# A change to a kernel

A Trainium2 kernel in raw Bass. Each change is traced through the code before it is run; then its result is given, and at the end why.

## The inputs

From the reference program:

~~~python
D_MODEL = 1024
BATCH = 1
SEQ = 512
DEPTH = 2
N_A_LAYERS = DEPTH // 2
N_B_LAYERS = DEPTH - N_A_LAYERS
MLSTM_HEADS = 8
MLSTM_QK_DIM = D_MODEL // 2 // MLSTM_HEADS
MLSTM_V_DIM = D_MODEL // MLSTM_HEADS
MLSTM_CHUNK = 64
MLSTM_SPLITS = [MLSTM_HEADS * MLSTM_QK_DIM, MLSTM_HEADS * MLSTM_QK_DIM, MLSTM_HEADS * MLSTM_V_DIM,
                MLSTM_HEADS * MLSTM_V_DIM, MLSTM_HEADS, MLSTM_HEADS]
MLSTM_IN = sum(MLSTM_SPLITS)
FOX_HEADS = 16
FOX_HEAD_DIM = D_MODEL // FOX_HEADS
FOX_BLOCK = 128
D_FF = 2816
CONV_WIDTH = 3
EPS = 1e-6
GRID_W = 64
CTX_LEN = 256
CHUNK = 128
A_GROUPS = 4
A_W = D_MODEL // 2
A_GROUP_DIM = A_W // A_GROUPS
B_HEAD_DIM = 64
B_W = D_MODEL // 2
B_HEADS = B_W // B_HEAD_DIM
WIN_H = 8
WIN_W = 16
MIX_IN = 2 * A_W + 3 * B_W
MIX_OUT = A_W + B_W
CONV_K = 31
CONV_W = D_MODEL
FFN = 4 * D_MODEL
N_EVEN = (DEPTH + 1) // 2
N_ODD = DEPTH // 2
NEG = -1e30
_drawn_inputs = setup_inputs
def setup_inputs(seed=0):
    out = dict(first_inputs(seed))
    for name, value in second_inputs(seed + 1).items():
        if name != "x":
            out[name + "_2"] = value
    return out
def setup_inputs(seed=0):
    import zlib
    import numpy as np
    out = dict(_drawn_inputs(seed))
    spreads = {}
    factors = {'ctx_2': 7.063,
     'c_ctx_2': 3.069,
     'norm_g_2': 3.366,
     'ln_v_g_2': 8.0,
     'b_sp_2': 7.914,
     'rpb_2': 64.0,
     'b_pw1_2': 35.934,
     'b_dw_2': 26.412,
     'ln_c_g_2': 41.724,
     'ln_c_b_2': 64.0,
     'b_pw2_2': 64.0}
    for name, (base, spread) in spreads.items():
        noise = np.random.default_rng([zlib.crc32(name.encode()), seed]).standard_normal(out[name].shape)
        drawn = base * np.exp(spread * noise) if base else spread * noise
        out[name] = __import__('jax').numpy.asarray(drawn.astype(out[name].dtype))
    for name, factor in factors.items():
        out[name] = (out[name] * factor).astype(out[name].dtype)
    return out
~~~

## The kernel

This version passes the check below. Parts that the changes do not touch are left out, as marked.

~~~python
from contextlib import ExitStack
import concourse.bass as bass
from concourse import mybir
ALU = mybir.AluOpType
ACT = mybir.ActivationFunctionType
AX = mybir.AxisListType
F32 = mybir.dt.float32
F32R = mybir.dt.float32r
P = 128
T = 512
TB = T // P
D = 1024
DT = D // P
CTX = 256
EPS = 1e-6
LN_EXP = "natural_log_exp_and_others"
# ... lines 17 to 21 left out
KC = 4
GC = 256
# ... lines 24 to 26 left out
V_TAPS = CONV_K - PE_TAPS
def ds(a, n):
    return bass.ds(a, n)
# ... lines 30 to 35 left out
ROW = {}
# ... lines 37 to 42 left out
def vector_dmas():
# ... lines 44 to 48 left out
            m = min(count - n, P - r % P)
            found.append((name, n, r, m))
            n += m
# ... lines 52 to 57 stand in the diff
    stages = [(name, 1, 8) for name in MIX_STAGES] + [("m_out", 4, 8)]
    def ffn1(layer):
        for part, n in enumerate((8, 8, 6)):
            stages.append((f"f{layer}_up{part}", n, 8))
            stages.append((f"f{layer}_down{part}", 4, n))
    def ffn2(layer):
        for part in range(4):
# ... lines 65 to 71 stand in the diff
    ffn2(0)
    stages.extend([("p_1", 8, 8), ("p_2", 4, 8)])
    ffn2(1)
    plan, c, g = {}, 0, 0
    for name, n, k in stages:
        plan[name] = dict(name=name, groups=n, ktiles=k, chunk=c, group=g)
# ... lines 78 to 80 left out
FILLS = ["pre0", "mlstm", "ffn0", "kv", "pre1", "fox", "ffn1", "ctx", "even", "mix", "mlp0", "odd", "conf", "mlp1"]
FILL = {name: 8 * i for i, name in enumerate(FILLS)}
# ... lines 83 to 88 left out
def build(nc, a, out, consts):
    plan, chunks = linear_plan()
    with ExitStack() as ctx:
        arena = ctx.enter_context(nc.sbuf_tensor("arena", [P, 212736 // 4], F32))
        origin = 16512
        def at(name, offset, shape, dt=F32):
            return nc.alloc_sbuf_tensor_at(name, shape, dt, offset=origin + offset)
        def sem(name):
            return ctx.enter_context(nc.semaphore(name))
        K = 1024
        X = at("X", 0, [P, DT, T])
        Y = at("Y", 16 * K, [P, DT, T])
        H_hi = at("H_hi", 32 * K, [P, DT, T], F32R)
        H_lo = at("H_lo", 48 * K, [P, DT, T], F32R)
# ... lines 103 to 110 left out
        VT = at("VT", 184 * K + 512, [P, VBLOCKS * P])
        S = at("S", 188 * K, [P, 4, T])
        SQ = at("SQ", 196 * K, [P, 2, T])
        Dg = at("Dg", 200 * K, [P, TB, P])
        root = Dg[:].rearrange("p b n -> p (b n)")
        o = [202 * K]
        def small(name, shape, dt=F32):
            n = 4
            for s in shape[1:]:
                n *= s
            t = at(name, o[0], shape, dt)
            o[0] += -(-n // 32) * 32
            return t
        ident = small("ident", [P, P])
        mask_ts = small("mask_ts", [P, P])
        mask_st = small("mask_st", [P, P])
# ... lines 127 to 133 stand in the diff
        n3 = small("n3", [P, 8, 4])
        mx = small("mx", [P, 4, 4])
        rsum = small("rsum", [P, 4, 4])
        cs = small("cs", [P, 16])
        mods = [small(f"mod{layer}", [P, 48]) for layer in range(2)]
        cmod = small("cmod", [P, 16])
# ... lines 140 to 146 left out
        tok = small("tok", [P, 48])
# ... lines 148 to 157 left out
        o_tm = at("o_tm", 16 * K, [P, TB, D])
        mL = at("mL", 188 * K, [P, 2, 1280])
        mN = at("mN", 198 * K, [P, T])
        xK = at("xK", 112 * K, [P, DT, T])
        xV = at("xV", 128 * K, [P, TB, D])
# ... lines 163 to 171 stand in the diff
        g_tm = at("g_tm", 24 * K, [P, TB, 512])
        nK = at("nK", 112 * K, [P, 4, T])
        nV = at("nV", 120 * K, [P, TB, 512])
# ... lines 175 to 185 left out
        G = ctx.enter_context(nc.psum_tensor("G", [P, 4, 512], F32))
        M = ctx.enter_context(nc.psum_tensor("M", [P, 4, 512], F32))
# ... lines 188 to 190 left out
        chunk_used = sem("chunk_used")
        pair_read = [sem(f"pair_read{p}") for p in range(2)]
        h_ready = sem("h_ready")
        h_hi = sem("h_hi")
        h_lo = sem("h_lo")
# ... lines 196 to 207 left out
        mod_s = sem("mod_s")
# ... lines 209 to 225 left out
        hid_l = sem("hid_l")
        row_a = sem("row_a")
        row_d = sem("row_d")
# ... lines 229 to 235 stand in the diff
            sem(k) for k in ("rp_dma tb_t tb_r tb_b tb_mm tb_e ctx_dma ct_t ct_c wsp_dma sg_t sg_w sg_dg sg_bc sg_b "
# ... lines 237 to 244 stand in the diff
        vt = lambda name, t: VT[:, ROW[name] + t:ROW[name] + t + 1]
        def group_of(name, g):
            return plan[name]["group"] + g
        def wait_read(eng, name, g):
            n = group_of(name, g)
            eng.wait_ge(pair_read[n % 2], n // 2 + 1)
        def wait_all_read(eng, name):
            last = plan[name]["groups"] - 1
            wait_read(eng, name, last - 1)
            wait_read(eng, name, last)
        first_use = lambda name, g: group_of(name, g) // 2
        used_after = lambda name: 4 + 2 * group_of(name, plan[name]["groups"])
        ident4 = ident[:].unsqueeze(1).to_broadcast([P, TB, P])
        def h_ready_wait(eng, name, t):
            eng.wait_ge(h_ready, READY[name] + t + 1)
        def fill_act(act, name, ready, shift, after, n=T, after_upper=None, tiles=range(DT)):
            if after:
                act.wait_ge(chunk_used, after)
            for t in tiles:
                if t == KC and after_upper:
                    act.wait_ge(chunk_used, after_upper)
                h_ready_wait(act, name, t)
# ... lines 267 to 270 left out
                ins.then_inc(h_hi, 1)
        def fill_dve(dve, name, produce, shift, after, n=T, after_upper=None):
            def low(t):
                if t == KC and after_upper:
                    dve.wait_ge(chunk_used, after_upper)
                dve.wait_ge(h_hi, FILL[name] + t + 1)
# ... lines 277 to 291 left out
        def split_act(act, name, ready, src):
            for t in range(DT):
                ready(t)
                act.activation(H_hi[:, t, :], src[:, t, :], ACT.Copy).then_inc(h_hi, 1)
        def split_dve(dve, name, src):
            for t in range(DT):
                dve.wait_ge(h_hi, FILL[name] + t + 1)
                dve.tensor_tensor(H_lo[:, t, :], src[:, t, :], H_hi[:, t, :], ALU.subtract).then_inc(h_lo, 1)
# ... lines 300 to 339 left out
        def pre_dve(dve, name, src, gain, shift, after, blocks=TB):
# ... lines 341 to 368 left out
        def group_steps(eng, name, split, evacuate, spare=None):
# ... lines 370 to 381 left out
        def groups(eng, name, split, evacuate, spare=None):
            finish(group_steps(eng, name, split, evacuate, spare))
        def two(tile, g):
            return tile[:, ds(g * 2, 2), :]
# ... lines 386 to 427 left out
        def ffn1_dve(dve, link, layer, spare=None):
# ... lines 429 to 473 left out
        MOD_UNITS = [(layer, block, quarter) for layer in range(2) for block in range(12) for quarter in range(4)]
# ... lines 475 to 482 left out
        def modulation_steps(dve, link, layer):
            first = 48 * layer
            for n in range(first, first + 48):
                _, block, quarter = MOD_UNITS[n]
                sums = [(0, mod_acc)] + ([(8, ctx_acc)] if layer == 0 and block < 4 else [])
                cols = slice(block * 512, block * 512 + 512)
# ... lines 489 to 491 left out
                for i, (vec, acc) in enumerate(sums):
                    if i:
                        yield
                    for kk in range(2):
# ... lines 496 to 499 left out
                        else:
                            one = dve.scalar_tensor_tensor(acc[:, cols], w, c, acc[:, cols], ALU.mult, ALU.add)
# ... lines 502 to 504 left out
                        one.then_inc(mod_used, 1)
                yield
# ... lines 507 to 513 stand in the diff
            pool.wait_ge(setup_p, 3)
            for c in (0, 32):
                pool.dma_start(rp[:, c:c + 31], a["rpb_2"].rearrange("a h r c -> (a h r) c")).then_inc(rp_dma, 16)
# ... lines 517 to 520 left out
            pool.wait_ge(h_lo, FILL["even"] + 8)
# ... lines 522 to 524 left out
        def mod_columns(pe, layer, first, end):
            if first == 0:
                pe.wait_ge(mod_used, 48 * layer + 48)
            for j in range(first, end):
                src = mod_acc[:, j * P:j * P + P] if j < 48 else ctx_acc[:, (j - 48) * P:(j - 48) * P + P]
                mm = pe.matmul(M[:, 3, j:j + 1], src, ones[:, 0:1], start=(j == 0), stop=(j >= 47),
                               skip_group_check=True)
            if (layer, end) in ((0, 64), (1, 16), (1, 48)):
                mm.then_inc(mod_s, 1)
        def mod_first(dve, link, layer):
            dve.wait_ge(mod_s, layer + 1)
# ... lines 536 to 544 left out
        def mod_rest(dve, link, layer):
            dve.wait_ge(mod_s, 2 * layer + 1)
# ... lines 547 to 555 left out
        HP = 64
# ... lines 557 to 574 left out
            def row(h):
                if h:
                    pe.wait_ge(ml["p"], 4 * h - 1)
                pe.matmul(M[:, 0, :], ident[0:8, h:h + 1].to_broadcast([8, P]), root[0:8, :], start=True,
                          stop=True).then_inc(ml["bc"], 1)
# ... lines 580 to 595 left out
            def turn(t, bank):
                pe.wait_ge(ml["y"], t + 1)
                for b in range(TB):
                    mm = pe.transpose(bank[:, b * P:b * P + P], o_tm[:, b, t * P:t * P + P], ident[:])
                mm.then_inc(ml["t"], 1)
# ... lines 601 to 614 left out
            def woven():
                for name in MIX_WOVEN:
                    yield from linear_units(name, H_hi, H_lo, mode[name[2]], need=h0)
# ... lines 618 to 657 left out
                    def out(i, p, _):
                        act.activation(two(mQ, g), G[:, 2 * p:2 * p + 2, :], ACT.Copy,
                                       scale=0.125).then_inc(pair_read[p], 1)
                elif name[2] == "k":
                    def out(i, p, _):
                        act.activation(two(mK, g), G[:, 2 * p:2 * p + 2, :], ACT.Copy).then_inc(pair_read[p], 1)
                elif name[2] == "v":
                    def out(i, p, _):
                        if g == 0:
                            act.wait_ge(row_t, 1)
                        act.activation(mV[:, :, 2 * g:2 * g + 2, 0:P],
                                       tokens_out(p).rearrange("p b (h n) -> p b h n", h=2),
                                       ACT.Copy).then_inc(pair_read[p], 1)
                else:
                    def out(i, p, _):
                        act.activation(o_tm[:, :, g * GC:g * GC + GC], tokens_out(p),
                                       ACT.Sigmoid).then_inc(pair_read[p], 1)
                        if g:
                            act.preload_act_table_set(LN_EXP)
# ... lines 677 to 717 left out
            def woven():
                for name in MIX_WOVEN:
                    yield from evacuations(name)
# ... lines 721 to 739 left out
        def turned(t):
            return G[:, t % 4, :] if t < 6 else M[:, t - 6, :]
# ... lines 742 to 751 left out
        def mlstm_dve(dve, link, spare):
# ... lines 753 to 775 left out
            def masked(h):
                dve.wait_ge(ml["bc"], h + 1)
                if h:
                    dve.wait_ge(ml["e"], 4 * h)
                dve.tensor_tensor(mN[:].rearrange("p (b n) -> p b n", b=4),
                                  mask_st[:].unsqueeze(1).to_broadcast([P, TB, P]),
                                  M[:, 0, :].rearrange("p (b n) -> p b n", b=4), ALU.subtract).then_inc(ml["n1"], 1)
# ... lines 783 to 789 left out
            def denominators(h):
# ... lines 791 to 799 left out
                dve.scalar_tensor_tensor(n2[:, h, :], n1[:, h, :], EPS * P, stat[:, h, 0:4], ALU.mult,
                                         ALU.add).then_inc(ml["z"], 1)
            def output(h):
                dve.wait_ge(ml["f"], 2 * h + 2)
                wait_read(dve, f"m_o{h // 2}", 0)
                for b in range(TB):
                    y = o_tm[:, b, h * P:h * P + P]
                    one = dve.scalar_tensor_tensor(y, M[:, 2 + b // 2, (b % 2) * (P + 1):(b % 2) * (P + 1) + P],
                                                   n3[:, h, b:b + 1], y, ALU.mult, ALU.mult)
                one.then_inc(ml["y"], 1)
            def woven():
                for name in MIX_WOVEN:
                    yield from lows(name)
            work = woven()
            for h in range(8):
# ... lines 815 to 825 left out
                if h < 7:
                    next(work)
                output(h)
                if h < 4:
# ... lines 830 to 839 stand in the diff
        def skewed(pairs, body, tail):
            for i in range(pairs):
                body(i, i == 0, i == pairs - 1)
            tail()
        def soft_pe(pe, c):
            d, ctx_keys = c["d"], c is near
            def scores(h, e, b):
                hs = slice(HP * e, HP * e + HP)
# ... lines 848 to 858 left out
            def turn(h, b):
                pe.wait_ge(d["pt"], h * 4 + (b + (2 if ctx_keys else 1)))
                pe.wait_ge(d["p"], h * 4 + (b + 1))
                for s in range(6 if ctx_keys else b + 1):
                    bank = 2 + s // 4 if ctx_keys else 2 + b % 2
                    mm = pe.transpose(M[:, bank, (s % 4) * P:(s % 4) * P + P], c["Lg"][:, b, s * P:s * P + P],
                                      ident[:])
                mm.then_inc(d["t"], 1)
            def values(h, e):
                pe.wait_ge(d["pt"], h * 4 + 6)
# ... lines 869 to 875 left out
                mm.then_inc(d["o"], 1)
            def row(h):
                pe.wait_ge(d["n0"], h + 1)
                pe.wait_ge(d["dg"], h + 1)
                pe.matmul(M[:, 1, :], ones[:], Dg[:].rearrange("p b n -> p (b n)"), start=True,
                          stop=True).then_inc(d["bc"], 1)
# ... lines 882 to 935 left out
            def row(h, e):
                act.wait_ge(d["bc"], h + 2)
                act.activation(c["N0"][:, e, :], M[:, 1, :], ACT.Copy).then_inc(d["n0"], 1)
# ... lines 939 to 955 left out
        def soft_dve(dve, link, c, keys_queries, values_in, out_tile, first_tile):
# ... lines 957 to 972 left out
                        link(dve.tensor_tensor_reduce(lg[:, b, 0:n], G[:, b, 0:n], c["N0"][:, e, 0:n], -1.0, least,
                                                      ALU.add, ALU.min, mx[:, b, 0:1]))
                        dve.memset(tok[:, 36 + b:37 + b], 0.0)
                        least = mx[:, b, 0:1]
                    one = dve.tensor_tensor_reduce(lg[:, b, n:n + P], G[:, b, n:n + P], c["N1"][:, e, n:n + P], -1.0,
                                                   least, ALU.add, ALU.min, mx[:, b, 1:2])
                one.then_inc(d["m"], 1)
            def scaled(h, b):
                dve.wait_ge(d["e"], h * 4 + (b + 3))
                n = T + CTX if ctx_keys else (b + 1) * P
                if ctx_keys:
                    link(dve.tensor_scalar(rsum[:, b, 0:1], rsum[:, b, 0:1], rsum[:, b, 1:2], None, ALU.add))
                link(dve.reciprocal(rsum[:, b, 2:3], rsum[:, b, 0:1]))
                dve.tensor_scalar(lg[:, b, 0:n], lg[:, b, 0:n], rsum[:, b, 2:3], None, ALU.mult).then_inc(d["p"], 1)
# ... lines 987 to 990 left out
            def masked(h, e):
                dve.wait_ge(d["n0"], h + 2)
                link(dve.tensor_tensor(c["N1"][:, e, :].rearrange("p (b n) -> p b n", b=4),
                                       c["N0"][:, e, :].rearrange("p (b n) -> p b n", b=4),
                                       mask_ts[:].unsqueeze(1).to_broadcast([P, TB, P]), ALU.add))
            def biases(h):
                link(dve.tensor_copy(tb_head[:], tbias[:, ds(h, 1)].rearrange("p a x k -> p (a x k)")))
            def output(h, e, i):
                dve.wait_ge(d["o"], h + 3)
                out_tile(e, i).then_inc(d["y"], 1)
            def body(i, first, last):
                for e in range(2):
                    h = i * 2 + e
                    for b in range(TB):
# ... lines 1005 to 1016 left out
                        if b == 3 and e == 1 and not last:
                            dve.wait_ge(d["s"], i * 8 + 8)
                            keys_queries(i + 1).then_inc(d["stg"], 1)
                        if b == 3 and not (first and e == 0):
                            output(h + (-1), 1 - e, i if e else i + (-1))
                        if b == 3 and e == 0:
                            dve.wait_ge(d["o"], i * 2 + 2)
                            values_in(i).then_inc(d["stv"], 1)
# ... lines 1025 to 1031 left out
            else:
                diagonal(0)
            keys_queries(0).then_inc(d["stg"], 1)
# ... lines 1035 to 1083 stand in the diff
            load_stage("c_v", cols(w_in, 2048))
            load_stage("n_u", cols(w_in, 0))
            load_stage("n_g", cols(w_in, 512))
            load_stage("n_q", cols(w_in, 1024))
            load_stage("n_k", cols(w_in, 1536))
# ... lines 1089 to 1100 left out
            sp.dma_start(out_v, x_tm[:]).then_inc(done, 16)
            sp.wait_ge(done, 16)
        def bias_rows_pe(pe):
            pe.wait_ge(rp_dma, 32)
            pe.transpose(M[0:64, 2, 0:120], rp[:], ident[0:120, 0:120]).then_inc(tb_t, 1)
        def bias_pe(pe):
            pe.wait_ge(tb_r, 2)
            wait_all_read(pe, "c_v")
            for i in range(0, 2):
                for q in range(2):
                    pe.wait_ge(sel_dma[q], i * 16 + 16)
                    for r in range(4):
                        pe.wait_ge(tb_e, i * 8 + (4 * q + r + 1))
                        for k in range(4):
                            mm = pe.matmul(G[:, r, k * 112:k * 112 + 112],
# ... lines 1116 to 1118 left out
                        if r < 3:
                            mm.then_inc(tb_b, 1)
# ... lines 1121 to 1188 left out
            def keys_queries(i):
                for dst, src in ((Kt[:, 0:T], nK), (Kt[:, T:T + CTX], cK), (near["Qp"], nQ)):
                    one = dve.tensor_copy(dst, src[:, ds(i, 1), :].rearrange("p a n -> p (a n)"))
                return one
            def values_in(i):
                dve.tensor_copy(near["Vp"][:, 0:T].rearrange("p (b n) -> p b n", b=4), nV[:, :, ds(i * P, P)])
                return dve.tensor_copy(near["Vp"][:, T:T + CTX].rearrange("p (b n) -> p b n", b=2),
                                       cV[:, :, ds(i * P, P)])
            def out_tile(e, i):
                return dve.tensor_copy(Y[HP * e:HP * e + HP, ds(i + 4, 1), :].rearrange("p a n -> p (a n)"),
                                       M[0:HP, 0, :])
# ... lines 1200 to 1202 left out
        def add_to_x(dve, name, mod, first, behind=None, spare=None):
# ... lines 1204 to 1342 left out
        def plain(act, name, dst, src=None, func=ACT.Copy, scale=1.0, then=None):
            def evacuate(i, p, g):
                s = src(p) if src else G[:, 2 * p:2 * p + 2, :]
                act.activation(dst(g), s, func, scale=scale).then_inc(pair_read[p], 1)
                if then:
                    then(i, p, g)
            groups(act, name, split_hi, evacuate)
# ... lines 1350 to 1399 left out
            def low(t):
                dve.wait_ge(h_hi, FILL["conf"] + t + 1)
                dve.tensor_tensor(H_lo[:, t, :], Y[:, t, :], H_hi[:, t, :], ALU.subtract).then_inc(h_lo, 1)
# ... lines 1403 to 1421 left out
        def _(sp):
# ... lines 1423 to 1430 left out
            def load_chunk(src, j, n=KC):
# ... lines 1432 to 1435 left out
                else:
                    sp.dma_start(dst, src).then_inc(raw_landed[j], 32)
# ... lines 1438 to 1446 left out
            def cols(w, first):
                wv = w.rearrange("(k p) n -> p k n", p=P)
                return lambda g: wv[:, :, ds(g * GC + first, GC)]
            def pairs(w, first, half):
# ... lines 1451 to 1468 left out
            def ffn1(layer):
                for part, n in enumerate((8, 8, 6)):
                    load_stage(f"f{layer}_up{part}", pairs(a["ffn_w_up"][layer], 8 * P * part, FF1))
                    down = a["ffn_w_down"][layer][8 * P * part:8 * P * part + n * P, :]
                    load_stage(f"f{layer}_down{part}", cols(down, 0))
# ... lines 1474 to 1481 stand in the diff
        @block.gpsimd
        def _(pool):
            pool.memset(v_rows[:], 0.0).then_inc(setup_p, 1)
            pool.memset(ones[:], 1.0).then_inc(chunk_used, 4)
# ... lines 1486 to 1488 left out
            pool.wait_ge(chunk_used, used_after("s0_down3"))
# ... lines 1490 to 1497 left out
        def _(pe):
            def linear_units(name, hi, lo, mode="F", need=None, n=T, behind=None):
                st = plan[name]
                for g in range(st["groups"]):
                    gg = group_of(name, g)
                    p = gg % 2
                    if first_use(name, g):
                        pe.wait_ge(pair_read[p], first_use(name, g))
# ... lines 1506 to 1546 left out
            def linear(name, hi, lo, mode="F", need=None, n=T, behind=None):
                finish(linear_units(name, hi, lo, mode, need, n, behind))
            def from_h(fill):
                return lambda t: pe.wait_ge(h_lo, FILL[fill] + t + 1)
# ... lines 1551 to 1592 left out
            for t in range(DT):
# ... lines 1594 to 1597 left out
                mm.then_inc(setup_t, 1)
# ... lines 1599 to 1601 left out
            def ctx_turns(g, p):
                pe.wait_ge(ctx_dma, 16)
                for t in (2 * g, 2 * g + 1):
                    if t >= 2:
                        pe.wait_ge(ct_c, t - 1)
                    for b in range(2):
                        mm = pe.transpose(M[:, 2 + t % 2, b * P:b * P + P], ctx_tm[:, b, t * P:t * P + P], ident[:])
                    mm.then_inc(ct_t, 1)
# ... lines 1610 to 1612 left out
            def ffn1(layer):
                base = HIDDEN[f"f{layer}"]
                for part in range(3):
                    summed = set()
                    def need(t):
# ... lines 1618 to 1620 left out
                        pe.wait_ge(h_lo, FILL[f"ffn{layer}"] + t + 1)
                    linear(f"f{layer}_up{part}", H_hi, H_lo, need=need,
                           behind=ctx_squares if layer == 1 and part == 2 else None)
                    behind = (None, ctx_turns if layer == 1 else None, squares_behind(f"fpost{layer}"))[part]
                    linear(f"f{layer}_down{part}", hid_hi, hid_lo,
                           need=lambda t, part=part: pe.wait_ge(hid_l, base + 8 * part + t + 2), behind=behind)
            ffn1(0)
            mod_columns(pe, 0, 0, 20)
            norm("kv", between=lambda t: mod_columns(pe, 0, 20 + 3 * t, 23 + 3 * t))
            mod_columns(pe, 0, 44, 64)
            linear("kv_v", H_hi, H_lo, "T", need=from_h("kv"))
            pe.wait_ge(g_lo, 2)
# ... lines 1633 to 1642 stand in the diff
        def _(act):
            act.wait_ge(c_dma, 80)
            act.wait_ge(lo_done, 4)
            act.wait_ge(setup_t, 1)
            act.activation(VT[:], G[:, 0:2, :].rearrange("p a n -> p (a n)")[:, 0:VBLOCKS * P],
                           ACT.Copy).then_inc(setup_c, 1)
            act.wait_ge(setup_c, 1)
            act.activation(cs[:], VT[:, ROW["c_2"]:ROW["c_2"] + 16], ACT.Sigmoid).then_inc(cs_ready, 1)
# ... lines 1651 to 1654 left out
            norm_act(act, "pre0", X, lambda t: act.wait_ge(x_ready, t + 1))
# ... lines 1656 to 1665 left out
            norm_act(act, "kv", X, x_from("fpost0"))
            act.wait_ge(g_zero, 1)
            act.dma_start(gate_w[1][0][:], a["kv_w"].rearrange("(k p) n -> p k n", p=P)[:, :, 2048:2064],
                          allow_slow_non_contiguous=True).then_inc(g_dma, 16)
# ... lines 1670 to 1681 stand in the diff
            unscaled_act(act, "ffn1", "post1", 1, used_after("x_out"))
            ffn1_act(act, 1)
            norm_act(act, "fpost1", None, None)
            second_act(act)
        @block.vector
        def _(dve):
            link = Chain(dve, chain_d)
            for n, (s, v) in enumerate(TOKENS):
                dve.memset(tok[:, 8 + n:9 + n], 0.0).then_inc(s, v)
            dve.wait_ge(c_dma, 80)
            for t in range(DT):
                dve.wait_ge(setup_t, t + 2)
                dve.tensor_copy(X[:, t, :], M[:, 2 + t % 2, :]).then_inc(x_ready, 1)
# ... lines 1695 to 1712 left out
            residual_dve(dve, "fpost0", lambda t: vt("norm_ffn_post", t))
            dve.wait_ge(x_ready, RESIDS["fpost0"] + 8)
            dve.memset(tok[:, 6:7], 0.0).then_inc(g_zero, 1)
            pre_dve(dve, "kv", X, lambda t: vt("kv_norm", t), None, used_after("f0_up2"))
            gate_weights_dve(dve, 1)
# ... lines 1718 to 1729 stand in the diff
                         lambda t: unscaled_dve(dve, "ffn1", 1, t - 2) if t >= 2 else None)
            unscaled_dve(dve, "ffn1", 1, 6)
            unscaled_dve(dve, "ffn1", 1, 7)
            ffn1_dve(dve, link, 1)
            lows = group_steps(dve, "c_k", split_lo, None)
# ... lines 1735 to 1738 left out
def finish(steps):
    for _ in steps:
        pass
class Chain:
# ... lines 1743 to 1751 left out
    def wait(self, behind):
        self.engine.wait_ge(self.semaphore, self.n - behind)
# ... lines 1754 to 1787 left out
~~~

## The check

Each version is built for the chip and then run in the instruction-level simulator with its race detector on. The run must end, and the outputs must be finite and agree with the reference within bounds. A version can fail by a data race, a semaphore race, a deadlock, NaN or inf, wrong values, a read of memory that it has not written, or a refusal by the build. The simulator fills memory that was never written with NaN and refuses most reads of bytes that still belong to an earlier tile.

## Change 1, to the kernel above

~~~diff
--- before.py
+++ after.py
@@ -52,6 +52,8 @@
     return found
 VECTOR_DMAS = len(vector_dmas())
 MIX_STAGES = ["m_q0", "m_k0", "m_v0", "m_o0", "m_v1", "m_o1", "m_q1", "m_k1", "m_v2", "m_o2", "m_v3", "m_o3"]
+FOX_STAGES = ["x_q0", "x_g0", "x_q1", "x_g1", "x_q2", "x_g2", "x_q3", "x_g3"]
+FOX_HEADS = 16
 MIX_FIRST, MIX_WOVEN = MIX_STAGES[:6], MIX_STAGES[6:]
 WOVEN_UNITS = [4, 4, 4, 4, 3, 3, 2, 0]
 def linear_plan():
@@ -65,7 +67,7 @@
             stages.append((f"s{layer}_up{part}", 4, 8))
             stages.append((f"s{layer}_down{part}", 4, 8))
     ffn1(0)
-    stages.extend([("kv_v", 4, 8), ("kv_k", 4, 8), ("x_q", 4, 8), ("x_g", 4, 8), ("x_out", 4, 8)])
+    stages.extend([("kv_v", 4, 8), ("kv_k", 4, 8)] + [(name, 1, 8) for name in FOX_STAGES] + [("x_out", 4, 8)])
     ffn1(1)
     stages.extend([("c_k", 2, 8), ("c_v", 2, 8), ("n_u", 2, 8), ("n_g", 2, 8), ("n_q", 2, 8), ("n_k", 2, 8),
                    ("n_v", 2, 8), ("n_out", 4, 8)])
@@ -127,7 +129,7 @@
         ones = small("ones", [P, P])
         eps = small("eps", [P, 1])
         gates_T = small("gates_T", [P, 3, TB, 8])
-        c_T = small("c_T", [P, TB, 16])
+        sel_x = small("sel_x", [16, 16], F32R)
         stat = small("stat", [P, 8, 8])
         n1 = small("n1", [P, 8, 4])
         n2 = small("n2", [P, 8, 4])
@@ -163,9 +165,12 @@
         xQ = at("xQ", 144 * K, [P, DT, T])
         att = at("att", 32 * K, [P, 8192])
         N0 = att[:, 2304:2816]
-        rows = att[:, 0:8192].rearrange("p (j n) -> p j n", n=T)
-        xPT0 = at("xPT0", 160 * K, [P, TB, T])
-        xPT1 = at("xPT1", 168 * K, [P, TB, T])
+        rows = at("rows", 144 * K, [P, 8, T])
+        xPT = [at(f"xPT{e}", (160 + 8 * e) * K, [P, TB, T]) for e in range(2)]
+        xN0 = at("xN0", 176 * K + 128, [P, 2, T])
+        xN1 = at("xN1", 180 * K + 128, [P, 2, T])
+        xL = at("xL", 188 * K, [P, TB, T])
+        x_row = at("x_row", 196 * K, [16, 2, T], F32R)
         ctx_tm = at("ctx_tm", 144 * K, [P, 2, D])
         ct = at("ct", 152 * K, [P, DT, CTX])
         ct_sq = at("ct_sq", 160 * K, [P, 2, CTX])
@@ -229,7 +234,7 @@
         row_t = sem("row_t")
         row_c = sem("row_c")
         ml = {k: sem(f"ml_{k}") for k in ("bc", "n1", "e", "s", "p", "num", "den", "ss", "z", "f", "y", "t")}
-        fx = {k: sem(f"fx_{k}") for k in ("stg", "dg", "bc", "n0", "s", "m", "e", "p", "t", "pt", "o", "y", "stv")}
+        fx = {k: sem(f"fx_{k}") for k in ("bc", "n0", "s", "m", "e", "p", "t", "pt", "o", "y")}
         na = {k: sem(f"na_{k}") for k in ("stg", "stv", "s", "m", "e", "p", "t", "pt", "o", "y")}
         (rp_dma, tb_t, tb_r, tb_b, tb_mm, tb_e, ctx_dma, ct_t, ct_c, wsp_dma, sg_t, sg_w, sg_dg, sg_bc, sg_b, sg_v,
          sg_r, sg_n, sg_m, glu_a, cv_d, cv_s, cv_m, cv_t, cv_y, cv_w, cv_pe, cv_v, fin_t, fin_m, fin_c) = [
@@ -237,8 +242,7 @@
                              "sg_v sg_r sg_n sg_m glu_a cv_d cv_s cv_m cv_t cv_y cv_w cv_pe cv_v fin_t fin_m "
                              "fin_c").split()]
         TOKENS = [(hid_l, 1), (tb_mm, 2), (tb_e, 4), (cv_pe, 2), (cv_d, 2)]
-        TOKENS += [(fx[k], 1) for k in ("n0", "bc")]
-        for d in (fx, na):
+        for d in (na,):
             TOKENS += [(d["t"], 4), (d["m"], 4), (d["pt"], 2), (d["e"], 2), (d["o"], 2), (d["y"], 1)]
         done = sem("done")
         block = ctx.enter_context(nc.Block())
@@ -507,7 +511,7 @@
         def pool_mod(pool):
             pool.wait_ge(h_lo, FILL["pre0"] + 8)
             mod_loads(pool, 0, 48)
-            pool.wait_ge(fx["y"], 17)
+            pool.wait_ge(fx["y"], FOX_HEADS)
             pool.dma_start(ctx_tm[:], a["ctx_2"].rearrange("a (b p) d -> p (a b) d", p=P)).then_inc(ctx_dma, 16)
             pool.wait_ge(chunk_used, used_after("f1_down2"))
             pool.memset(rp[:], NEG).then_inc(setup_p, 1)
@@ -830,10 +834,6 @@
                     next(work)
             finish(work)
             low_turned(dve, range(6, 8))
-        fox = dict(d=fx, pairs=8, Kp=att[:, 0:512], Qp=att[:, 512:1024],
-                   Vp=att[:, 1024:1536], N0=att[:, 1536:2560].rearrange("p (e n) -> p e n", e=2),
-                   N1=att[:, 2560:3584].rearrange("p (e n) -> p e n", e=2),
-                   Lg=att[:, 3584:5632].rearrange("p (q n) -> p q n", q=4), PT=(xPT0, xPT1))
         near = dict(d=na, pairs=4, Kp=att[:, 0:768], Qp=att[:, 768:1280], Vp=att[:, 1280:2048],
                     Lg=att[:, 2048:5120].rearrange("p (q n) -> p q n", q=4),
                     PT=(att[:, 5120:8192].rearrange("p (s n) -> p s n", s=6), nPT1))
@@ -1035,49 +1035,275 @@
             if not ctx_keys:
                 masked(0, 0)
             skewed(c["pairs"], body, tail)
-        def fox_pe(pe):
-            pe.wait_ge(row_c, 4)
-            for b in range(TB):
-                mm = pe.transpose(M[:, 3, b * 16:b * 16 + 16], rows[0:16, 4, b * P:b * P + P], ident[0:16, 0:16])
-            mm.then_inc(row_t, 1)
-            wait_all_read(pe, "x_g")
-            soft_pe(pe, fox)
+        def units_by(h, b):
+            return 2 + sum(1 for k in range(26) if (k // 2, 2 * (k % 2)) <= (h, b)) if (h, b) >= (0, 0) else 2
+        def evacuated_by(h, b, each):
+            done = units_by(*divmod(4 * h + b, 4))
+            return sum((done >= 4 * m + 2) + (each - 1) * (done >= 4 * m + 4) for m in range(7))
+        def fox_pe(pe, linear, linear_units, from_h, squares_behind):
+            def scores(h, b):
+                n, hs = 4 * h + b, slice(HP * (h % 2), HP * (h % 2) + HP)
+                if b == 0 and h % 4 == 0:
+                    wait_read(pe, f"x_q{h // 4}", 0)
+                if n >= 2:
+                    pe.wait_ge(fx["m"], n - 1)
+                pe.matmul(M[:, b % 2, 0:(b + 1) * P], xQ[hs, h // 2, b * P:b * P + P], xK[hs, h // 2, 0:(b + 1) * P],
+                          start=True, stop=True).then_inc(fx["s"], 1)
+            def turn(h, b):
+                n = 4 * h + b
+                if n:
+                    pe.wait_ge(fx["pt"], n)
+                pe.wait_ge(fx["p"], n + 1)
+                for s in range(b + 1):
+                    mm = pe.transpose(M[:, 2, s * P:s * P + P], xL[:, b, s * P:s * P + P], ident[:])
+                mm.then_inc(fx["t"], 1)
+            def values(h):
+                pe.wait_ge(fx["pt"], 4 * h + 4)
+                pe.wait_ge(fx["n0"], min(h + 3, FOX_HEADS))
+                if h:
+                    pe.wait_ge(fx["y"], h)
+                for s in range(TB):
+                    mm = pe.matmul(M[0:HP, 3, s * P:T], xV[:, s, HP * h:HP * h + HP], xPT[h % 2][:, s, s * P:T],
+                                   start=(s == 0), stop=(s == TB - 1), skip_group_check=True)
+                mm.then_inc(fx["o"], 1)
+            def row(h):
+                if h == 0:
+                    pe.wait_ge(row_c, 5)
+                elif h >= 3:
+                    pe.wait_ge(fx["y"], h - 2)
+                if h:
+                    pe.wait_ge(fx["n0"], h)
+                chosen = sel_x[:, h:h + 1].to_broadcast([16, P])
+                for part in range(2):
+                    mm = pe.matmul(M[:, 3, :], chosen, x_row[:, part, :], start=(part == 0), stop=(part == 1))
+                mm.then_inc(fx["bc"], 1)
+            linear("kv_k", H_hi, H_lo, need=from_h("kv"))
+            row(0)
+            linear("x_q0", H_hi, H_lo, need=from_h("pre1"))
+            def woven():
+                for name in FOX_STAGES[1:]:
+                    yield from linear_units(name, H_hi, H_lo, need=from_h("pre1"))
+            work = woven()
+            next(work)
+            wait_all_read(pe, "kv_k")
+            scores(0, 0)
+            next(work)
+            outs = linear_units("x_out", H_hi, H_lo, need=from_h("fox"), behind=squares_behind("post1"))
+            for h in range(FOX_HEADS):
+                for b in range(TB):
+                    if b < 3:
+                        scores(h, b + 1)
+                    elif h < FOX_HEADS - 1:
+                        scores(h + 1, 0)
+                    if b % 2 == 0 and h < 13:
+                        next(work)
+                    if (h, b) in ((14, 2), (15, 0), (15, 2)):
+                        next(outs)
+                    if b == 1 and h < FOX_HEADS - 1:
+                        row(h + 1)
+                    if b == 3:
+                        turn(h, 0)
+                        if h:
+                            values(h - 1)
+                    elif h:
+                        turn(h - 1, b + 1)
+                if h == 12:
+                    finish(work)
+            for b in range(1, TB):
+                turn(FOX_HEADS - 1, b)
+            values(FOX_HEADS - 1)
+            finish(outs)
         def fox_act(act):
+            def keys_out(i, p, g):
+                act.activation(two(xK, g), G[:, 2 * p:2 * p + 2, :], ACT.Copy).then_inc(pair_read[p], 1)
+            def high(t):
+                h_ready_wait(act, "pre1", t)
+                act.activation(H_hi[:, t, :], S[:, t % 4, :], ACT.Copy).then_inc(h_hi, 1)
+            def evacuations(name):
+                g = int(name[3])
+                if name[2] == "q":
+                    def out(i, p, _):
+                        if g == 0:
+                            act.wait_ge(row_c, 5)
+                        act.activation(two(xQ, g), G[:, 2 * p:2 * p + 2, :], ACT.Copy,
+                                       scale=0.125).then_inc(pair_read[p], 1)
+                else:
+                    def out(i, p, _):
+                        act.activation(two(Y, g), G[:, 2 * p:2 * p + 2, :], ACT.Sigmoid).then_inc(pair_read[p], 1)
+                        act.preload_act_table_set(LN_EXP)
+                return group_steps(act, name, split_hi, out)
+            act.wait_ge(mod_s, 1)
+            keys = group_steps(act, "kv_k", split_hi, keys_out)
+            next(keys)
             act.wait_ge(g_mm, 2)
-            act.wait_ge(chunk_used, used_after("x_g"))
-            act.wait_ge(h_lo, FILL["pre1"] + 8)
             act.activation(rows[0:16, 1, :], M[0:16, 2, :], ACT.Identity, bias=b_x[:, 0:1]).then_inc(row_a, 1)
+            next(keys)
+            next(keys)
             act.wait_ge(row_d, 2)
             act.activation(rows[0:16, 2, :], rows[0:16, 2, :], ACT.Exp).then_inc(row_a, 1)
             act.wait_ge(row_a, 6)
-            act.activation(rows[0:16, 9, :], rows[0:16, 2, :], ACT.Ln, bias=1.0).then_inc(row_a, 1)
-            act.wait_ge(row_t, 2)
-            soft_act(act, fox)
-            split_act(act, "fox", lambda t: act.wait_ge(fx["y"], 17), Y)
+            act.activation(rows[0:16, 6, :], rows[0:16, 2, :], ACT.Ln, bias=1.0).then_inc(row_a, 1)
+            for _ in range(3):
+                next(keys)
+            act.wait_ge(row_c, 3)
+            act.activation(x_row[:, 0, :], rows[0:16, 4, :], ACT.Copy, scale=-1.0).then_inc(row_c, 1)
+            for _ in range(3):
+                next(keys)
+            act.wait_ge(chunk_used, used_after("kv_k") - 1)
+            for t in range(KC):
+                high(t)
+            next(keys)
+            act.wait_ge(chunk_used, used_after("kv_k"))
+            for t in range(KC, DT):
+                high(t)
+            finish(keys)
+            def exps(h, b):
+                act.wait_ge(fx["m"], 4 * h + b + 1)
+                act.activation(xL[:, b, 0:(b + 1) * P], xL[:, b, 0:(b + 1) * P], ACT.Exp, bias=mx[:, b, 1:2],
+                               scale=-1.0, accum_out=rsum[:, b, 0:1]).then_inc(fx["e"], 1)
+            def turned(h, b):
+                if b == 0 and h >= 2:
+                    act.wait_ge(fx["o"], h - 1)
+                act.wait_ge(fx["t"], 4 * h + b + 1)
+                act.activation(xPT[h % 2][:, 0:b + 1, b * P:b * P + P],
+                               M[:, 2, 0:(b + 1) * P].rearrange("p (s n) -> p s n", n=P),
+                               ACT.Copy).then_inc(fx["pt"], 1)
+            def row(h):
+                act.wait_ge(fx["bc"], h + 1)
+                act.activation(xN0[:, h % 2, :], M[:, 3, :], ACT.Copy).then_inc(fx["n0"], 1)
+            def mixed(t):
+                act.wait_ge(fx["y"], 2 * t + 2)
+                act.activation(H_hi[:, t, :], Y[:, t, :], ACT.Copy).then_inc(h_hi, 1)
+            row(0)
+            finish(evacuations("x_q0"))
+            def woven():
+                for name in FOX_STAGES[1:]:
+                    yield from evacuations(name)
+            work, taken = woven(), 0
+            for h in range(FOX_HEADS):
+                for b in range(TB):
+                    exps(h, b)
+                    if b == 3:
+                        turned(h, 0)
+                    elif h:
+                        turned(h - 1, b + 1)
+                    if b == 2 and h < FOX_HEADS - 1:
+                        row(h + 1)
+                    for _ in range(evacuated_by(h, b - 2, 3) - taken):
+                        next(work)
+                        taken += 1
+                    n = 4 * h + b - 4 * 13 - 2
+                    if 0 <= n < 6:
+                        if n == 0:
+                            act.wait_ge(chunk_used, used_after("x_g3"))
+                        mixed(n)
+            finish(work)
+            mixed(6)
+            for b in range(1, TB):
+                turned(FOX_HEADS - 1, b)
+            mixed(7)
         def fox_dve(dve, link):
-            dve.wait_ge(chunk_used, used_after("x_g"))
-            link(dve.memset(rows[0:16, 8, :], 1.0))
+            def produce(t):
+                if t >= KC:
+                    dve.wait_ge(h_lo, FILL["pre1"] + t - 3)
+                dve.scalar_tensor_tensor(S[:, t % 4, :], X[:, t, :], vt("norm_mix_pre", 8 + t), root, ALU.mult,
+                                         ALU.mult).then_inc(h_ready, 1)
+            def low(t):
+                dve.wait_ge(h_hi, FILL["pre1"] + t + 1)
+                dve.tensor_tensor(H_lo[:, t, :], S[:, t % 4, :], H_hi[:, t, :], ALU.subtract).then_inc(h_lo, 1)
+            lows = group_steps(dve, "kv_k", split_lo, None)
+            next(lows)
+            link(dve.memset(rows[0:16, 5, :], 1.0))
+            dve.tensor_copy(sel_x[:], ident[0:16, 0:16])
             dve.wait_ge(row_a, 5)
             dve.scalar_tensor_tensor(rows[0:16, 2, :], rows[0:16, 1, :], -1.0, rows[0:16, 1, :], ALU.mult,
                                      ALU.min).then_inc(row_d, 1)
+            next(lows)
             dve.wait_ge(row_a, 7)
-            link(dve.scalar_tensor_tensor(rows[0:16, 3, :], rows[0:16, 1, :], 0.0, rows[0:16, 9, :], ALU.min,
+            link(dve.scalar_tensor_tensor(rows[0:16, 3, :], rows[0:16, 1, :], 0.0, rows[0:16, 6, :], ALU.min,
                                           ALU.subtract))
-            dve.tensor_tensor_scan(rows[0:16, 4, :], rows[0:16, 8, :], rows[0:16, 3, :], 0.0, ALU.mult,
-                                   ALU.add).then_inc(row_c, 2)
-            dve.wait_ge(row_t, 2)
-            link(dve.tensor_copy(c_T[:].rearrange("p b h -> p (b h)"), M[:, 3, 0:64]))
-            wait_all_read(dve, "x_g")
-            def keys_queries(i):
-                dve.tensor_copy(fox["Kp"], xK[:, ds(i, 1), :].rearrange("p a n -> p (a n)"))
-                return dve.tensor_copy(fox["Qp"], xQ[:, ds(i, 1), :].rearrange("p a n -> p (a n)"))
-            def values_in(i):
-                return dve.tensor_copy(fox["Vp"].rearrange("p (b n) -> p b n", b=4), xV[:, :, ds(i * P, P)])
-            def out_tile(e, i):
-                yv = Y[HP * e:HP * e + HP, ds(i, 1), :].rearrange("p a n -> p (a n)")
-                return dve.tensor_tensor(yv, M[0:HP, 0, :], yv, ALU.mult)
-            soft_dve(dve, link, fox, keys_queries, values_in, out_tile, 0)
-            split_dve(dve, "fox", Y)
+            dve.tensor_tensor_scan(rows[0:16, 4, :], rows[0:16, 5, :], rows[0:16, 3, :], 0.0, ALU.mult,
+                                   ALU.add).then_inc(row_c, 1)
+            next(lows)
+            next(lows)
+            dve.wait_ge(row_c, 4)
+            dve.scalar_tensor_tensor(x_row[:, 1, :], rows[0:16, 4, :], -1.0, x_row[:, 0, :], ALU.mult,
+                                     ALU.subtract).then_inc(row_c, 1)
+            next(lows)
+            next(lows)
+            for t in range(KC):
+                produce(t)
+            for t in range(KC):
+                low(t)
+                produce(t + KC)
+            next(lows)
+            for t in range(KC, DT):
+                low(t)
+            finish(lows)
+            def logits(h, b):
+                n, e = b * P, h % 2
+                dve.wait_ge(fx["s"], 4 * h + b + 1)
+                if h:
+                    dve.wait_ge(fx["t"], 4 * (h - 1) + b + 1)
+                dve.memset(tok[:, 32 + b:33 + b], 0.0)
+                least = 3.0e38
+                if b:
+                    link(dve.tensor_tensor_reduce(xL[:, b, 0:n], M[:, b % 2, 0:n], xN0[:, e, 0:n], -1.0, least, ALU.add,
+                                                  ALU.min, mx[:, b, 0:1]))
+                    dve.memset(tok[:, 36 + b:37 + b], 0.0)
+                    least = mx[:, b, 0:1]
+                dve.tensor_tensor_reduce(xL[:, b, n:n + P], M[:, b % 2, n:n + P], xN1[:, e, n:n + P], -1.0, least,
+                                         ALU.add, ALU.min, mx[:, b, 1:2]).then_inc(fx["m"], 1)
+            def scaled(h, b):
+                dve.wait_ge(fx["e"], 4 * h + b + 1)
+                link(dve.reciprocal(rsum[:, b, 2:3], rsum[:, b, 0:1]))
+                part = xL[:, b, 0:(b + 1) * P]
+                dve.tensor_scalar(part, part, rsum[:, b, 2:3], None, ALU.mult).then_inc(fx["p"], 1)
+            def masked(h):
+                dve.wait_ge(fx["n0"], h + 1)
+                link(dve.tensor_tensor(xN1[:, h % 2, :].rearrange("p (b n) -> p b n", b=4),
+                                       xN0[:, h % 2, :].rearrange("p (b n) -> p b n", b=4),
+                                       mask_ts[:].unsqueeze(1).to_broadcast([P, TB, P]), ALU.add))
+            def output(h):
+                dve.wait_ge(fx["o"], h + 1)
+                if h % 4 == 0:
+                    wait_read(dve, f"x_g{h // 4}", 0)
+                y = Y[HP * (h % 2):HP * (h % 2) + HP, h // 2, :]
+                dve.tensor_tensor(y, M[0:HP, 3, :], y, ALU.mult).then_inc(fx["y"], 1)
+            def mixed(t):
+                dve.wait_ge(h_hi, FILL["fox"] + t + 1)
+                dve.tensor_tensor(H_lo[:, t, :], Y[:, t, :], H_hi[:, t, :], ALU.subtract).then_inc(h_lo, 1)
+            masked(0)
+            finish(group_steps(dve, "x_q0", split_lo, None))
+            def woven():
+                for name in FOX_STAGES[1:]:
+                    yield from group_steps(dve, name, split_lo, None)
+            work, taken = woven(), 0
+            for h in range(FOX_HEADS):
+                for b in range(TB):
+                    logits(h, b)
+                    if b >= 2:
+                        scaled(h, b - 2)
+                    elif h:
+                        scaled(h - 1, b + 2)
+                    if b == 0 and h >= 2:
+                        output(h - 2)
+                    if b == 3 and h < FOX_HEADS - 1:
+                        masked(h + 1)
+                    for _ in range(evacuated_by(h, b - 2, 2) - taken):
+                        next(work)
+                        taken += 1
+                    n = 4 * h + b - 4 * 13 - 3
+                    if 0 <= n < 6:
+                        mixed(n)
+            finish(work)
+            last = FOX_HEADS - 1
+            output(last - 1)
+            scaled(last, 2)
+            scaled(last, 3)
+            mixed(6)
+            output(last)
+            mixed(7)
         def second_loads(sp, load_stage, cols, pairs):
             w_in = a["w_in_2"][0]
             load_stage("c_k", cols(w_in, 1536))
@@ -1474,8 +1700,8 @@
             ffn1(0)
             load_stage("kv_v", cols(a["kv_w"], 1024))
             load_stage("kv_k", cols(a["kv_w"], 0))
-            load_stage("x_q", cols(a["fox_w_qg"][0], 0))
-            load_stage("x_g", cols(a["fox_w_qg"][0], 1024))
+            for name in FOX_STAGES:
+                load_stage(name, cols(a["fox_w_qg"][0], {"q": 0, "g": 1024}[name[2]] + GC * int(name[3])))
             load_stage("x_out", cols(a["fox_w_out"][0], 0))
             ffn1(1)
             second_loads(sp, load_stage, cols, pairs)
@@ -1633,10 +1859,7 @@
             for t in range(DT):
                 gate_rows(1, 16, t)
             linear("kv_k", H_hi, H_lo, need=from_h("kv"))
-            linear("x_q", H_hi, H_lo, need=from_h("pre1"))
-            linear("x_g", H_hi, H_lo, need=from_h("pre1"))
-            fox_pe(pe)
-            linear("x_out", H_hi, H_lo, need=from_h("fox"), behind=squares_behind("post1"))
+            fox_pe(pe, linear, linear_units, from_h, squares_behind)
             ffn1(1)
             second_pe(pe, linear, norm, from_h, spread, squares_behind)
         @block.scalar
@@ -1670,12 +1893,6 @@
             fill_act(act, "kv", None, None, used_after("f0_up2"))
             gate_weights_act(act, 1)
             plain(act, "kv_v", lambda g: xV[:, :, ds(g * GC, GC)], tokens_out)
-            plain(act, "kv_k", lambda g: two(xK, g))
-            fill_act(act, "pre1", None, None, used_after("kv_k") - 1, T, used_after("kv_k"))
-            act.wait_ge(mod_s, 1)
-            plain(act, "x_q", lambda g: two(xQ, g), None, ACT.Copy, 0.125)
-            plain(act, "x_g", lambda g: two(Y, g), None, ACT.Sigmoid)
-            act.preload_act_table_set(LN_EXP)
             fox_act(act)
             plain(act, "x_out", lambda g: two(Y, g), then=squares_act(act, "post1", Y, "x_out"))
             norm_act(act, "post1", None, None)
@@ -1718,12 +1935,6 @@
             mod_first(dve, link, 0)
             mod_rest(dve, link, 0)
             groups(dve, "kv_v", split_lo, None)
-            groups(dve, "kv_k", split_lo, None)
-            fill_dve(dve, "pre1", lambda t, dst: dve.scalar_tensor_tensor(dst, X[:, t, :], vt("norm_mix_pre", 8 + t),
-                                                                          root, ALU.mult, ALU.mult),
-                     None, used_after("kv_k") - 1, T, used_after("kv_k"))
-            groups(dve, "x_q", split_lo, None)
-            groups(dve, "x_g", split_lo, None)
             fox_dve(dve, link)
             groups(dve, "x_out", split_lo, None)
             residual_dve(dve, "post1", lambda t: vt("norm_mix_post", 8 + t),
~~~

### Trace

1. Inventory, in diff order.
 - FOX_STAGES and FOX_HEADS=16 added; x_q and x_g, formerly 4 groups each, become eight one-group stages.
 - `c_T` (256 B per partition) becomes `sel_x` [16,16] F32R.
 - `rows` moves from `att` to 144K; xPT stays at 160K/168K; xN0, xN1 at 176K+128 and 180K+128; xL at 188K; x_row at 196K.
 - fx loses "stg", "dg", "stv"; fx tokens dropped; Pool waits `fx["y"]` for 16 instead of 17.
 - Dict `fox` removed; fox_pe, fox_act, fox_dve rewritten, taking in kv_k and the pre1 fill.
 - SP loads FOX_STAGES in order.
 - PE block: x_q, x_g and x_out lines replaced by `fox_pe(pe, linear, ...)`. ACT block: kv_k, fill, x_q, x_g lines removed. DVE block: likewise.

2. Plan arithmetic. Twelve mix groups (0 to 11), then f0 8+4+8+4+6+4=34 (12 to 45), kv_v 46 to 49, kv_k 50 to 53, x_q0 54, x_g0 55, up to x_g3 61, x_out 62 to 65. The total stays at eight groups for q and g, so x_out keeps its numbers. Every x_q is even (G banks 0,1), every x_g odd (banks 2,3). The SP columns are `GC * int(name[3])` plus 0 or 1024, which match the old slices.

3. Space. xL 188K to 196K equals S; x_row 196K to 200K equals SQ; Dg begins at 200K. xN0 ends at 180K+128, xN1 at 184K+128, below VT at 184K+512. xPT ends at 176K. `rows` 144K to 160K lies on xQ; the first xQ evacuation waits `row_c` 5. The small area shrinks. The placement of other tensors is in lines left out.

4. Counts on row_c. The old scan added 2 and PE waited 4, so the base is 2. Now the scan gives 3, ACT's `x_row[:, 0, :]` gives 4, DVE's `x_row[:, 1, :]` gives 5, and PE's row(0) waits 5. row_a keeps 5, 6, 7. These agree. `row_d` 2 is unchanged.

5. Operands of row(h). sel_x is written by DVE from `ident` before the row_c increment that row(0) waits for. Both matmul operands are F32R and written as F32R; output M[:,3,:] is 512 columns, one bank. part 0 is -c rounded, part 1 is -c minus part 0, so the sum is -c, which the -1.0 scale and min then treat as before. Legal, and the values are right.

6. Who issues kv_k on each engine? ACT: the line `plain(act, "kv_k", lambda g: two(xK, g))` is removed, and fox_act makes `keys = group_steps(act, "kv_k", split_hi, keys_out)`. Once. DVE: `groups(dve, "kv_k", split_lo, None)` is removed, and fox_dve makes `lows`. Once. PE: the hunk keeps `linear("kv_k", H_hi, H_lo, need=from_h("kv"))` as a context line, directly before `fox_pe(...)`, and fox_pe itself contains `linear("kv_k", H_hi, H_lo, need=from_h("kv"))` before row(0). The hunk header, 10 lines to 7, agrees: for, gate_rows, linear kv_k, fox_pe, ffn1, second_pe, @block. So PE runs kv_k twice.

7. Does a wait hold the second pass back? First pass: group 50 (p=0) waits pair_read[0] ≥ 25, group 51 waits pair_read[1] ≥ 25, group 52 waits pair_read[0] ≥ 26, group 53 waits pair_read[1] ≥ 26. After ACT's four evacuations each counter stands at 27. Second pass: `pe.wait_ge(pair_read[p], first_use(name, g))` has the same numbers, 25, 25, 26, 26, all met already by the time the first pass reached groups 52 and 53. `from_h("kv")` waits FILL["kv"]+t+1 on h_lo, also met. Semaphores do not fall in the printed code, and any weight wait in the lines left out depends on the plan numbers by name, so it repeats values already reached.

8. What the second pass touches in PSUM. Its group 51 writes G banks 2,3 for all 128 partitions. Those banks hold group 53 from the first pass, which ACT reads by `act.activation(two(xK, g), G[:, 2 * p:2 * p + 2, :], ACT.Copy)`. ACT can read only after group 53's matmuls end, and PE then goes straight on through second-pass groups 50 and 51 without waiting for pair_read[1]=27. PE's program order says nothing about ACT. So a PE write and an ACT read of banks 2,3 have nothing between them. The Trainium skill's PSUM page says a TensorE write and a ScalarE read in the same bank and quadrant at once raise a collision, and that the hardware does not arbitrate.

9. What it reads in SBUF. ACT's fill does `act.wait_ge(chunk_used, used_after("kv_k") - 1)` and then `high(t)` writes H_hi[:, 0..3]. used_after("kv_k") = 4+2*54 = 112. The first pass alone brings chunk_used to 112, since each group counts 2. ACT may then overwrite H_hi with pre1 while the second pass still reads H_hi as kv: again no order. DVE's `low(t)` waits only for h_hi and overwrites H_lo beneath the same reads. The weight slots are freed by the same counts.

10. Does it hang first instead? The second pass adds 8 to chunk_used, so every later wait on it is met early rather than late; later waits in the printed code are all wait_ge. The extra counts let splits overrun slots still in use, which adds further races, not a stall. Nothing printed makes a cycle. The increments all come from PE in order, so no semaphore race stands out ahead of the memory one.

11. Remaining places, briefly.
 - scores n waits fx["m"] ≥ n-1 before reusing bank n%2, so tile n-2 has been reduced.
 - turn n waits pt n before writing bank 2 again.
 - Bank 3: row(h+1) at b=1 of h waits y h-1; values(h-1) at b=3 waits n0 h+2 and y h-1, so row(h+1) has been copied and output(h-2) done. At h=5: row(6) waits y 4, values(4) waits n0 7 and y 4. Consistent.
 - xL reuse: logits(h,b) waits t 4(h-1)+b+1, so the transpose has read the row.
 - Pool's wait for y 16 follows output(15), hence all scores on xQ, before ctx_tm is loaded at 144K.

12. Weighing. The new softmax pipeline holds together in the printed lines, but PE issues kv_k twice while ACT and DVE serve it once. The earliest consequence is an unordered PE write against ACT's evacuation of G, together with H_hi and H_lo rewritten under the second pass. It needs no particular timing, because no semaphore orders the pairs. Wrong xK values would follow, but the race detector should meet the race first. The forecast is a data race.

Verdict before the run: it fails with a data race (chance of passing: 3 in 100).

### Result

The version failed with a data race.

~~~text
RaceCondition: Single-core race (core 0)
READ(H_hi_51) without proper synchronization with prior op WRITE(H_hi_51) which is Activation instruction #450, but this READ is only synchronized with Activation instructions through #445.
Prior Instruction I-15847 : ACT Activation wait:S[h_ready]>=17 out=[dt.float32r@H_hi_51_set:[[4096, 128], [1, 512]]] in=[dt.float32@S_62_set:[[2048, 128], [1, 512]], 0, 1, 0] func=ActivationFunctionType.Copy  update:S[h_hi]++1
Current Instruction I-5443 :  PE Matmult wait:S[h_lo]>=25 out=[dt.float32@G_set:[[2048, 128], [1, 512]]] in=[dt.float32r@H_hi_51_set:[[4096, 128], [1, 512]], dt.float32r@w_hi_54_set:[[4096, 128], [1, 128]]] start_tensor_calc=True stop_tensor_calc=False tile_size=(128, 128) tile_position=(0, 0) 
~~~

## Trying a fix

Steps 6 and 9 found this fault. The Matmult waiting for `h_lo` ≥ 25, which is `FILL["kv"]` 24 plus 1, belongs to the second `kv_k` pass; ACT #450, waiting for `h_ready` ≥ 17, is the `pre1` `high(t)` write. Only the PE block's call goes.

~~~diff
--- before.py
+++ after.py
@@ -1859,5 +1859,4 @@
             for t in range(DT):
                 gate_rows(1, 16, t)
-            linear("kv_k", H_hi, H_lo, need=from_h("kv"))
             fox_pe(pe, linear, linear_units, from_h, squares_behind)
             ffn1(1)
~~~

One `kv_k` pass remains, directly before `row(0)`, so `chunk_used` 112 again means that its reads of `H_hi` have ended, and four evacuations answer four groups. No space or token changes. The remaining risk is a fault hidden so far in the new pipeline, above all the `x_out` units woven into heads 14 and 15, whose weight splits rest on left-out lines. The printed counts agree, so a pass is likely. Chance of passing: 87 in 100.

The patched version passed the check.

The run confirms that one `kv_k` pass on PE clears the reported race, and that the woven `x_out` units pass; the patched version was not run on a chip. The deletion cures the fault and gives up no part of the change. "`chunk_used` 112" is false: with `m_out` counted, `used_after("kv_k")` is 4 + 2*58 = 120. That `h_ready` 17 marks `pre1` rests on READY, which is left out, so it is likely only.

## Why change 1 failed

A wait for at least a count orders an access after the increments that it counts, and after nothing later. A repeated pass waits again for the first pass's values. Those waits do not hold ACT's later write back until the repeated reads are done, nor the reads until the write is done. Before the change PE, ACT and DVE each ran the stage once. On a chip `H_hi` may hold pre1 data when read as kv, and the G banks risk the collision of the Trainium skill's PSUM page (not run).

The trace in hindsight. The forecast before the change's run was right. Step 6 decided it: comparing the removed lines engine by engine showed that ACT and DVE lost their `kv_k` lines and PE kept its own. Step 2 is false: it leaves out the four groups of `("m_out", 4, 8)`, so every group number it gives after the mix groups is four too low. `kv_k` has groups 54 to 57, x_q0 is 58 and x_out is 66 to 69.

Steps 7 to 9 carry the error: the waits are 27, 27, 28, 28, the counters stand at 29, and `used_after("kv_k")` is 120. The shift is even, so the G banks named in steps 2 and 8 are right. The waits are still already met in the second pass, and the eight extra increments hold, so the conclusion stands. Step 10 is false where it says that the increments of `chunk_used` all come from PE: `pool.memset(ones[:], 1.0).then_inc(chunk_used, 4)` adds the 4 that `used_after` starts from, which changes nothing here.

Step 12 put the G pair beside H_hi as the earliest consequence. The message names H_hi, the pair of step 9; no message shows the G pair. The patched version has neither, since both need the second pass. Its passing bears out steps 4, 5 and 11 for the simulator. Step 3 left the placement of other tensors open, and step 7's weight waits rested on left-out lines.

To carry over. When a stage moves into a helper on several engines, list for each engine the call removed and the call added; a stage also left in its old place runs twice on that engine, and waits with the first pass's counts do not keep the second pass apart from what other engines do after the first.
